# A change to a kernel

A Trainium2 kernel in raw Bass. Each change is traced through the code before it is run; then its result is given, and at the end why.

## The inputs

From the reference program:

~~~python
D_MODEL = 1024
BATCH = 1
SEQ = 256
DEPTH = 2
GRID_W = 64
CTX_LEN = 256
D_FF = ((8 * D_MODEL // 3 + 255) // 256) * 256
HALF_STEP = 0.5
N_MOD = 9
RMS_EPS = 1e-6
NEG_INF = -1e30
CONV_CH = D_MODEL // 4
CONV_K = 3
POOL_CH = D_MODEL // 4
POOL_WINDOWS = (2, 4, 8, 16)
POOL_GROUP = POOL_CH // 4
NA_HEAD_DIM = 64
NA_CH = D_MODEL // 2
NA_HEADS = NA_CH // NA_HEAD_DIM
NA_KH_MAX = 8
NA_KW = 16
NA_QC = 16
NA_KB = NA_QC + NA_KW - 1
D_MIX = CONV_CH + POOL_CH + NA_CH
OFF_B = CONV_CH
OFF_C = 2 * CONV_CH
OFF_P = 3 * CONV_CH
OFF_Q = 3 * CONV_CH + POOL_CH
OFF_K = OFF_Q + NA_CH
OFF_V = OFF_K + NA_CH
D_IN = OFF_V + NA_CH
DEPTH_2 = 1
D_MIX_2 = D_MODEL
RET_HEADS = 4
RET_DK = 128
RET_DV = 128
RET_CHUNK = 128
NSA_HEADS = 8
NSA_KV_GROUPS = 2
NSA_HPG = NSA_HEADS // NSA_KV_GROUPS
NSA_DH = 64
CMP_LEN = 32
CMP_STRIDE = 16
CMP_HID = 256
SEL_BLOCK = 64
SEL_TOPN = 16
WINDOW = 512
Q_BLOCK = 128
FORCED_SCORE = 1e9
ROPE_THETA = 10000.0
PEER_HEADS = 8
PEER_NKEYS = 128
def setup_inputs(seed=0):
    out = dict(first_inputs(seed))
    for name, value in second_inputs(seed + 1).items():
        if name != "x":
            out[name + "_2"] = value
    return out
def setup_inputs(seed=0):
    import zlib
    import numpy as np
    out = dict(_drawn_inputs(seed))
    spreads = {}
    factors = {'b_mod': 3.187,
     'norm_g': 4.059,
     'rpb': 8.0,
     'b_ada_2': 3.094,
     'g_norm_mix_2': 7.786,
     'pe_cmp_k_2': 8.0,
     'pe_cmp_v_2': 7.004,
     'w_cmp_k1_2': 3.443,
     'b_cmp_k1_2': 8.0,
     'w_cmp_k2_2': 3.182,
     'b_cmp_v1_2': 41.377,
     'g_norm_ffn_2': 6.626,
     'g_norm_final_2': 7.736}
    for name, (base, spread) in spreads.items():
        noise = np.random.default_rng([zlib.crc32(name.encode()), seed]).standard_normal(out[name].shape)
        drawn = base * np.exp(spread * noise) if base else spread * noise
        out[name] = __import__('jax').numpy.asarray(drawn.astype(out[name].dtype))
    for name, factor in factors.items():
        out[name] = (out[name] * factor).astype(out[name].dtype)
    return out
~~~

## The kernel

This version passes the check below. Parts that the changes do not touch are left out, as marked.

~~~python
from contextlib import ExitStack
import numpy as np
import concourse.bass as bass
from concourse import mybir
F32 = mybir.dt.float32
F32R = mybir.dt.float32r
U32 = mybir.dt.uint32
ALU = mybir.AluOpType
ACT = mybir.ActivationFunctionType
AX = mybir.AxisListType.X
P = 128
D = 1024
KT = D // P
S = 256
T2 = 2 * S
LAYERS = 2
D_FF = 2816
FT = D_FF // P
N_MOD = 9
LAYER_UNITS = N_MOD * KT // 2
MOD_UNITS = LAYERS * LAYER_UNITS + 6 * KT // 2
# ... lines 22 to 24 left out
NS = 4
UNIT = KT * P
HALF = UNIT // 2
# ... lines 28 to 33 stand in the diff
BIAS_ROWS = 6
R_Q, R_K, N_Q, N_KC, N_KS, N_KW, N_VC, R_G = 0, 4, 8, 12, 13, 14, 15, 16
N_PROJ = 20
# ... lines 37 to 41 left out
PH, TOPK, NK = 8, 16, 128
SLOTS = PH * TOPK
COLS = {}
def _columns():
    at = 0
# ... lines 47 to 56 left out
    at = 0
# ... lines 58 to 63 left out
class Signal:
    def __init__(self, ctx, nc, name):
        self.sem = ctx.enter_context(nc.semaphore(name))
        self.base = 0
    def at(self, n):
        return n + self.base
    def passed(self, n):
        self.base += n
class Stream:
    def __init__(self, ctx, nc, segments):
        self.nc, self.segments = nc, segments
        self.ring = ctx.enter_context(nc.sbuf_tensor("weight_ring", [P, NS, UNIT], F32))
        self.hi = ctx.enter_context(nc.sbuf_tensor("weight_hi", [P, 2, UNIT], F32R))
        self.lo = ctx.enter_context(nc.sbuf_tensor("weight_lo", [P, 2, UNIT], F32R))
        self.loaded = [ctx.enter_context(nc.semaphore(f"unit_loaded{s}")) for s in range(NS)]
        self.rounded = ctx.enter_context(nc.semaphore("unit_rounded"))
        self.split = ctx.enter_context(nc.semaphore("unit_split"))
# ... lines 81 to 85 left out
    def round(self, act, c, j, halves=(0, 1)):
# ... lines 87 to 95 left out
    def subtract(self, dve, c, j, halves=(0, 1)):
# ... lines 97 to 102 left out
    def half(self, pe, c, j, i):
# ... lines 104 to 116 left out
    def load(self, eng, lo, hi):
        hi = min(hi, self.total)
        first = 0
        for src, n in self.segments:
            a, b = max(lo, first), min(hi, first + n)
            if a < b:
                cycles = (b - a) // NS if a >= NS and (b - a) // NS >= 2 else 0
                if cycles:
                    with eng.Fori(0, cycles) as i:
                        for j in range(NS):
                            eng.wait_ge(self.split, 2 * NS * i + 2 * (a + j - NS + 1))
                            eng.dma_start(self.ring[:, (a + j) % NS, :], src[NS * i + (a + j - first)])\
                               .then_inc(self.loaded[(a + j) % NS], 16)
                for g in range(a + NS * cycles, b):
                    if g >= NS:
                        eng.wait_ge(self.split, 2 * (g - NS + 1))
                    eng.dma_start(self.ring[:, g % NS, :], src[g - first]).then_inc(self.loaded[g % NS], 16)
# ... lines 134 to 140 left out
        last = nc.tensor.matmul(out, a_lo, b_hi, start=False, stop=stop and n == len(pairs) - 1)
    return last
def split_activations(nc, hi, lo, x):
# ... lines 144 to 159 stand in the diff
    def __init__(self, ctx, nc, dram):
        def sb(name, shape, dt=F32):
            return ctx.enter_context(nc.sbuf_tensor(name, shape, dt))
        def sig(name):
            return Signal(ctx, nc, name)
        self.nc, self.dram, self.extra = nc, dram, {}
        self.bank = [ctx.enter_context(nc.psum_tensor(f"bank{b}", [P, 512], F32)) for b in range(8)]
        self.x2 = sb("x2", [P, KT, S])
        self.cols = sb("cols", [P, N_COLS])
        self.silu_c = sb("silu_c", [P, KT, 2])
        self.silu_c2 = sb("silu_c2", [P, KT])
        self.mod_sums = sb("mod_sums", [P, MOD_UNITS, 4])
        self.mods = [sb(f"mod{l}", [P, N_MOD * KT, 2]) for l in range(LAYERS)]
        self.gains = [sb(f"gain{l}", [P, 3, KT, 2]) for l in range(LAYERS)]
        self.half_gates = [sb(f"half_gate{l}", [P, 2, KT, 2]) for l in range(LAYERS)]
        self.mod2 = sb("mod2", [P, 6 * KT])
        self.gain2 = sb("gain2", [P, 2, KT])
# ... lines 177 to 193 stand in the diff
        self.iota = sb("iota", [P, P])
        self.split_in = sig("split_in")
        self.ffn_step = sig("ffn_step")
        self.gelu_done = sig("gelu_done")
        self.scored, self.scores_read, self.maxed = sig("scored"), sig("scores_read"), sig("maxed")
        self.exped, self.probs, self.turned = sig("exped"), sig("probs"), sig("turned")
        self.moved, self.mixed = sig("moved"), sig("mixed")
    def col(self, name, at=0, n=None):
        lo, size = COLS[name]
        return self.cols[:, lo + at:lo + (size if n is None else at + n)]
    def take(self, ctx, width, words):
        sb = lambda name, shape, dt: ctx.enter_context(self.nc.sbuf_tensor(f"{name}_{width}", shape, dt))
        self.hi, self.lo = sb("operand_hi", [P, KT, width], F32R), sb("operand_lo", [P, KT, width], F32R)
        self.arena, self.words = sb("arena", [P, words], F32), words
    def take_more(self, ctx, name, words=0, **more):
        sb = lambda n, shape, dt: ctx.enter_context(self.nc.sbuf_tensor(f"{n}_{name}", shape, dt))
        if words:
            self.extension = sb("extension", [P, words], F32)
        for buffer, (shape, dt) in more.items():
            self.extra[buffer] = sb(buffer, shape, dt)
    def part(self, at, *shape):
        n = int(np.prod(shape))
        if at < self.words:
            assert at + n <= self.words
            flat = self.arena[:, at:at + n]
        else:
            flat = self.extension[:, at - self.words:at - self.words + n]
# ... lines 221 to 225 left out
A_X, A_H, A_RSTD = 0, 4096, 8192
# ... lines 227 to 230 left out
A_BIAS = A_V + 2048
A_SC = A_BIAS + NA_H * BIAS_ROWS * GRID
A_PT = A_SC + 2048
# ... lines 234 to 240 stand in the diff
    instruction.then_inc(signal.sem, 1)
    eng.wait_ge(signal.sem, signal.base)
class Norm:
    def __init__(self, chip, x, h, root, rstd, gain, shift, groups, width, split=True):
        self.chip, self.x, self.h, self.root, self.rstd = chip, x, h, root, rstd
# ... lines 246 to 257 stand in the diff
                shift = 0.0 if self.shift is None else self.shift(kt, g)
                last = nc.scalar.activation(self.h[:, kt, lo:hi], self.h[:, kt, lo:hi], ACT.Identity,
                                            bias=shift, scale=self.gain(kt, g))
            last.then_inc(c.h_ready.sem, 1)
    def tensor(self, pe):
        c, nc, t = self.chip, self.chip.nc, self.t
        for kt in range(KT):
            pe.wait_ge(c.squared.sem, c.squared.at(kt + 1))
            last = nc.tensor.matmul(c.bank[7][:, 0:t], c.ones[:, :], self.h[:, kt, 0:t],
                                    start=(kt == 0), stop=(kt == KT - 1))
        last.then_inc(c.summed.sem, 1)
    def vector(self, dve):
        c, nc, t = self.chip, self.chip.nc, self.t
        dve.wait_ge(c.rooted.sem, c.rooted.at(1))
        in_order(dve, c.dve_step, nc.vector.reciprocal(self.rstd[:, 0:t], self.root[:, 0:t]))
        for kt in range(KT):
            nc.vector.tensor_tensor(self.h[:, kt, 0:t], self.x[:, kt, 0:t], self.rstd[:, 0:t], ALU.mult)\
                .then_inc(c.scaled.sem, 1)
            if self.split and kt:
# ... lines 277 to 282 stand in the diff
        first, rest = split_activations(nc, c.hi[:, kt, 0:t], c.lo[:, kt, 0:t], self.h[:, kt, 0:t])
        in_order(dve, c.dve_step, first)
        rest().then_inc(c.split_in.sem, 1)
    def end(self):
        c = self.chip
        c.squared.passed(KT)
        c.summed.passed(1)
        c.rooted.passed(1)
        c.scaled.passed(KT)
# ... lines 292 to 383 stand in the diff
    u0 = layer * LAYER_UNITS
    for b in range(2):
        src = chip.mod_sums[:, u0 + lo * KT // 2:u0 + hi * KT // 2, :].rearrange("p u (g b) -> p u g b", b=2)[:, :, :, b]
        bias = chip.col("b_mod", layer * N_MOD * KT + lo * KT + b, (hi - lo) * KT - b)[:, ::2]
# ... lines 388 to 398 stand in the diff
def finish_mod2(chip, dve):
    nc = chip.nc
    src = chip.mod_sums[:, LAYERS * LAYER_UNITS:MOD_UNITS, 0:2]
    in_order(dve, chip.dve_step, nc.vector.tensor_tensor(
        chip.mod2[:, :].rearrange("p (u b) -> p u b", b=2), src, chip.col("b_ada").rearrange("p (u b) -> p u b", b=2), ALU.add))
# ... lines 404 to 460 stand in the diff
                lambda kt, g: chip.gains[layer][:, i, kt, g:g + 1],
                lambda kt, g: chip.mods[layer][:, 3 * i * KT + kt, g:g + 1],
# ... lines 463 to 490 stand in the diff
                        pe.wait_ge(chip.gated.sem, chip.gated.at(n - 1))
# ... lines 492 to 500 stand in the diff
                    if r >= 2:
                        pe.wait_ge(chip.added.sem, chip.added.at(r - 1))
# ... lines 503 to 517 stand in the diff
                        act.wait_ge(stream.used, stream.used_at(NS * c + (u0 + j)))
# ... lines 519 to 531 stand in the diff
                    stream.subtract(dve, c, u0 + j + 2, [0])
                    if j % 2:
                        g, hi, lo = gate_buf[:, i, 0:t], hid_hi[:, 2 * c + i, 0:t], hid_lo[:, 2 * c + i, 0:t]
                        dve.wait_ge(chip.silu_done.sem, chip.silu_done.at(n + 1))
                        dve.wait_ge(stream.used, stream.used_at(NS * c + (u0 + j)))
                        nc.vector.tensor_tensor(g, g, chip.bank[2 * i + 1][:, 0:t], ALU.mult).then_inc(chip.ffn_step.sem, 1)
                        dve.wait_ge(chip.ffn_step.sem, chip.ffn_step.at(2 * n + 1))
                        first, rest = split_activations(nc, hi, lo, g)
                        first.then_inc(chip.ffn_step.sem, 1)
                        dve.wait_ge(chip.ffn_step.sem, chip.ffn_step.at(2 * n + 2))
# ... lines 542 to 554 stand in the diff
                    dve.wait_ge(stream.used, stream.used_at(u0 + 2 * nh + n))
                    for g, (lo, hi) in enumerate(norm.groups):
                        last = nc.vector.scalar_tensor_tensor(x[:, n, lo:hi], chip.bank[4 + n % 2][:, lo:hi],
                                                              chip.half_gates[layer][:, which, n, g:g + 1], x[:, n, lo:hi],
# ... lines 559 to 572 stand in the diff
    norm.end()
    chip.ffn_step.passed(2 * FT)
# ... lines 575 to 578 left out
def stage_mix_in(chip, stream, layer, last):
    nc, d = chip.nc, chip.dram
    norm = norm1(chip, layer, 1, T2)
    hi, lo = chip.hi, chip.lo
    u, v = chip.part(A_U, 16, T2), chip.part(A_V, 4, 512)
    bias = chip.part(A_BIAS, NA_H * BIAS_ROWS * GRID)
    width = [S if last and n < CH_K else T2 for n in range(16)]
    with nc.Block() as block:
        @block.sync
        def _(sp):
            sp.dma_start(bias, d["rel_bias"][layer]).then_inc(chip.table.sem, 16)
            sp.dma_start(chip.extra["pool_w"][:, :, :], d["pool_w"][layer]).then_inc(chip.table.sem, 16)
            sp.dma_start(chip.extra["pool_inv"][:, :, :], d["pool_inv"]).then_inc(chip.table.sem, 16)
            stream.load_ahead(sp, 20)
        @block.gpsimd
        def _(pool):
            pool.wait_ge(chip.table.sem, chip.table.at(48))
            for half in range(2):
                b = bias[half * GRID:(half + 1) * GRID, :].rearrange("p (r k) -> p r k", k=GRID)
                lo, hi = b[:, :, 0:GRID - 16], b[:, :, 16:GRID]
                in_order(pool, chip.pool_step, nc.gpsimd.affine_select(
                    out=lo, in_=lo, compare_op=ALU.is_ge, fill=NEG, base=8,
                    pattern=[[0, NA_H * BIAS_ROWS], [1, GRID - 16]], channel_multiplier=-1))
                in_order(pool, chip.pool_step, nc.gpsimd.affine_select(
                    out=hi, in_=hi, compare_op=ALU.is_ge, fill=NEG, base=7 - 16,
                    pattern=[[0, NA_H * BIAS_ROWS], [-1, GRID - 16]], channel_multiplier=1))
# ... lines 605 to 636 left out
        def _(dve):
            norm.vector(dve)
            for n in range(20):
                stream.subtract(dve, 0, n + 2)
# ... lines 641 to 806 left out
    for sig in (chip.scored, chip.scores_read, chip.maxed, chip.exped, chip.probs, chip.turned, chip.copied):
# ... lines 808 to 811 left out
def stage_add_product(chip, stream, x, y, gate, groups):
    nc, t = chip.nc, groups[-1][1]
    with nc.Block() as block:
        @block.sync
        def _(sp):
            stream.load_ahead(sp, KT)
        @block.tensor
        def _(pe):
            for n in range(KT):
                if n >= 4:
                    pe.wait_ge(chip.added.sem, chip.added.at(n - 3))
                stream.chunk(pe, 0, n, chip.bank[n % 4][:, 0:t], lambda kt: (chip.hi[:, kt, 0:t], chip.lo[:, kt, 0:t]),
                             ready=chip.split_in if n == 0 else None)
        @block.scalar
        def _(act):
            for kt in range(KT):
                nc.scalar.activation(chip.hi[:, kt, 0:t], y[:, kt, 0:t], ACT.Copy).then_inc(chip.copied.sem, 1)
            for n in range(KT):
                stream.round(act, 0, n + 2)
        @block.vector
        def _(dve):
# ... lines 833 to 836 left out
            for n in range(KT):
                stream.subtract(dve, 0, n + 2, [0])
                dve.wait_ge(stream.used, stream.used_at(n))
                for g, (lo, hi) in enumerate(groups):
                    last = nc.vector.scalar_tensor_tensor(x[:, n, lo:hi], chip.bank[n % 4][:, lo:hi], gate(n, g),
# ... lines 842 to 871 left out
    norm = Norm(chip, chip.part(A_X, KT, T2), chip.x2, chip.part(A_RSTD + 512, 512), chip.part(A_RSTD, 512),
                lambda kt, g: chip.col("final_g", kt, 1), None, [(0, S)], S, split=False)
# ... lines 874 to 884 left out
    norm = norm2(chip, 0, B_T2, B_Y)
    hi, lo, u = chip.hi, chip.lo, chip.part(B_U, N_PROJ, S)
# ... lines 887 to 889 left out
        def _(sp):
            sp.dma_start(chip.part(B_TAB, N_TAB), d["tables"]).then_inc(chip.table.sem, 16)
            for n, k in enumerate("kv"):
                sp.dma_start(chip.part(B_W1 + 4096 * n, 16, 256), d[f"cmp_{k}1"]).then_inc(chip.table.sem, 16)
                sp.dma_start(chip.part(B_W2 + 128 * n, 2, 64), d[f"cmp_{k}2"]).then_inc(chip.table.sem, 16)
            stream.load_ahead(sp, 28)
            sp.wait_ge(chip.table.sem, chip.table.at(80))
# ... lines 897 to 933 left out
        def _(dve):
            norm.vector(dve)
            for n in range(28):
                stream.subtract(dve, 0, n + 2)
# ... lines 938 to 942 left out
    at, n = TAB[name]
# ... lines 944 to 949 left out
        def _(pe):
            for k, (lo, hi) in enumerate(pairs):
                perm = table(chip, "perm128" if lo < ROPE_WIDE else "perm64")
                mm = nc.tensor.matmul(chip.bank[k][:, 0:(hi - lo) * S], perm,
                                      u[:, lo:hi, :].rearrange("p a b -> p (a b)"), start=True, stop=True)
                mm.then_inc(chip.turned.sem, 1)
# ... lines 956 to 1033 left out
    for sig, n in ((chip.scored, 4), (chip.probs, 4), (chip.product, 4), (chip.copied, 2), (chip.summed, 4),
                   (chip.squared, 1), (chip.rooted, 1), (chip.scaled, 1), (chip.silu_done, 1)):
# ... lines 1036 to 1045 left out
    s_c, mask01, add = chip.part(B_C, 16, 16), table(chip, "cmp_mask", 2, 16), table(chip, "cmp_add", 2, 16)
# ... lines 1047 to 1136 left out
    for sig, n in ((chip.gated, 1), (chip.scored, 1), (chip.maxed, 1), (chip.exped, 1), (chip.probs, 1), (chip.product, 5),
                   (chip.silu_done, 4), (chip.copied, 1), (chip.turned, 1)):
# ... lines 1139 to 1248 left out
    for sig in (chip.scored, chip.scores_read, chip.maxed, chip.exped, chip.probs, chip.turned, chip.copied):
# ... lines 1250 to 1254 left out
    norm = norm2(chip, 1, E_SC2, E_H)
# ... lines 1256 to 1259 left out
        def _(sp):
            sp.dma_start(keys, chip.dram["subkeys"]).then_inc(chip.table.sem, 16)
            stream.load_ahead(sp, 16)
# ... lines 1263 to 1293 left out
        def _(dve):
            norm.vector(dve)
            for n in range(16):
                stream.subtract(dve, 0, n + 2)
# ... lines 1298 to 1310 left out
def stage_retrieve(chip):
# ... lines 1312 to 1319 left out
    slots = chip.part(E_N, 3, SLOTS)
# ... lines 1321 to 1329 left out
    with nc.Block() as block:
# ... lines 1331 to 1342 left out
        def _(dve):
# ... lines 1344 to 1374 left out
            for tt in range(2):
# ... lines 1376 to 1385 left out
                for h in range(PH):
                    last = nc.vector.tensor_tensor(
# ... lines 1388 to 1420 left out
            def keep(c, j):
                if j % 2:
                    act.wait_ge(chip.spread.sem, chip.spread.at(HOTS * c + (j + 1)))
                    nc.scalar.activation(weight[:, bass.ds(HOTS * c + (j - 1), 2), :].rearrange("p a b -> p (a b)"),
                                         chip.bank[4 + j // 2][:, 0:2 * P], ACT.Copy).then_inc(chip.kept.sem, 1)
# ... lines 1426 to 1451 left out
    for sig in (chip.maxed, chip.exped, chip.probs, chip.turned, chip.columns_there):
        sig.passed(2)
    for sig in (chip.hot0, chip.spread):
# ... lines 1455 to 1462 left out
    steps = NK
    with nc.Block() as block:
        @block.sync
        def _(sp):
            stream.load_ahead(sp, 2 * steps)
# ... lines 1468 to 1531 left out
def stage_finish(chip, out):
    nc = chip.nc
    o = chip.part(0, 2, D)
    norm = Norm(chip, chip.x2, chip.part(8192, KT, S), chip.part(4096, S), chip.part(4096 + S, S),
                lambda kt, g: chip.col("g_final", kt, 1), None, [(0, S)], S, split=False)
    with nc.Block() as block:
        @block.scalar
        def _(act):
            for n in range(4):
                nc.scalar.activation(o[:, n // 2, (n % 2) * 512:(n % 2 + 1) * 512], chip.bank[4 + n][:, :], ACT.Copy)\
                    .then_inc(chip.copied.sem, 1)
# ... lines 1543 to 1551 left out
        def _(dve):
            for kt in range(KT):
                dve.wait_ge(chip.turned.sem, chip.turned.at(2 * (kt // 2) + 2))
                nc.vector.scalar_tensor_tensor(chip.x2[:, kt, :], chip.bank[kt // 2][:, (kt % 2) * S:(kt % 2 + 1) * S],
                                               chip.mod2[:, 5 * KT + kt:5 * KT + kt + 1], chip.x2[:, kt, :], ALU.mult, ALU.add)
    chip.copied.passed(4)
    chip.turned.passed(KT)
    with nc.Block() as block:
# ... lines 1560 to 1563 left out
        def _(sp):
            sp.wait_ge(chip.h_ready.sem, chip.h_ready.at(KT))
            sp.dma_start(out, norm.h).then_inc(chip.table.sem, 16)
            sp.wait_ge(chip.table.sem, chip.table.at(16))
def build(nc, dram, out):
    with ExitStack() as ctx:
        chip = Chip(ctx, nc, dram)
# ... lines 1571 to 1573 left out
        segments += [(dram["w_second"], 28 + KT + 16), (dram["experts"], 2 * NK)]
        stream = Stream(ctx, nc, segments)
# ... lines 1576 to 1582 stand in the diff
                groups = [(0, S)] if last else [(0, S), (S, T2)]
# ... lines 1584 to 1592 stand in the diff
                with ExitStack() as sublayer:
                    chip.take_more(sublayer, f"mixer{l}", A_MIXER)
                    stage_mix_in(chip, stream, l, last)
                    stage_mix(chip, stream, l, last)
                    stage_add_product(chip, stream, chip.part(A_X, KT, T2), chip.part(A_Y, KT, T2),
# ... lines 1598 to 1604 stand in the diff
            chip.take(second, S, B_WORDS)
            chip.take_more(second, "experts", act_hi=([P, 2, S], F32R), act_lo=([P, 2, S], F32R))
# ... lines 1607 to 1617 left out
def _layout(inp):
    def blocks(w):
        n = w.shape[1]
        return w.reshape(KT, P, n // P, P).transpose(2, 1, 0, 3).reshape(n // P, P, UNIT)
    def rows(w):
# ... lines 1623 to 1632 left out
    for l in range(LAYERS):
        for k in range(2):
            a_b = blocks(inp["ffn_w_in"][l, k])
            w2 = inp["ffn_w_out"][l, k].reshape(FT, P, KT, P)
            n0 = 0
# ... lines 1638 to 1650 left out
    parts = {"cc": cc, "c2": vec(inp["c_2"][0]), "b_mod": vec(inp["b_mod"]), "norm_g": vec(inp["norm_g"]),
# ... lines 1652 to 1723 left out
    dram = {k: nc.dram_tensor(f"in_{k}", v.shape, mybir.dt.from_np(v.dtype), kind="ExternalInput").ap()
            for k, v in arrays.items()}
# ... lines 1726 to 1729 left out
~~~

## The check

Each version is built for the chip and then run in the instruction-level simulator with its race detector on. The run must end, and the outputs must be finite and agree with the reference within bounds. A version can fail by a data race, a semaphore race, a deadlock, NaN or inf, wrong values, a read of memory that it has not written, or a refusal by the build. The simulator fills memory that was never written with NaN and refuses most reads of bytes that still belong to an earlier tile.

## Change 1, to the kernel above

~~~diff
--- before.py
+++ after.py
@@ -28,6 +28,7 @@
 MOD_UNIT = 2 * UNIT
 HIDDEN = (8, 8, 6)
 FFN_UNITS = 2 * FT + KT * len(HIDDEN)
+FIRST_UNITS = 2 * KT // 2
 CH_B, CH_C, CH_POOL, CH_Q, CH_K = 2, 4, 6, 8, 12
 NA_H, DH = 8, 64
 GRID = 64
@@ -144,16 +145,8 @@
     first = nc.vector.tensor_copy(hi, x)
     return first, lambda: nc.vector.tensor_tensor(lo, x, hi.bitcast(F32), ALU.subtract)
 def over_units(eng, n, body):
-    for j in range(min(NS, n)):
-        body(0, j)
-    whole = n // NS
-    if whole > 1:
-        with eng.Fori(1, whole) as c:
-            for j in range(NS):
-                body(c, j)
-    if whole:
-        for j in range(n - whole * NS):
-            body(whole, j)
+    for u in range(n):
+        body(u // NS, u % NS)
 def static(c):
     return isinstance(c, int)
 class Chip:
@@ -177,17 +170,19 @@
         self.ident = sb("ident", [P, P])
         self.ones = sb("ones", [P, P])
         self.eps = sb("eps", [P, 1])
+        self.ones_r = sb("ones_r", [P, 2], F32R)
         self.squared, self.summed, self.rooted = sig("squared"), sig("summed"), sig("rooted")
         self.scaled, self.h_ready = sig("scaled"), sig("h_ready")
         self.dve_step, self.act_step, self.pool_step = sig("dve_step"), sig("act_step"), sig("pool_step")
-        self.table = sig("table")
+        self.table, self.loaded_x, self.constants = sig("table"), sig("loaded_x"), sig("constants")
         self.product, self.copied, self.added = sig("product"), sig("copied"), sig("added")
         self.silu_done, self.gated = sig("silu_done"), sig("gated")
         self.mod_loaded = [sig("mod_loaded0"), sig("mod_loaded1")]
         self.hot0, self.hot1, self.spread, self.kept = sig("hot0"), sig("hot1"), sig("spread"), sig("kept")
         self.columns_there = sig("columns_there")
         self.mod_first = [sig(f"mod_first{n}") for n in range(4)]
-        self.mod_step, self.mod_summed, self.mod_diag = sig("mod_step"), sig("mod_summed"), sig("mod_diag")
+        self.mod_step, self.mod_summed = sig("mod_step"), sig("mod_summed")
+        self.mod_rounded, self.mod_split = sig("mod_rounded"), sig("mod_split")
         self.nmax, self.rsum = sb("nmax", [P, 4]), sb("rsum", [P, 4])
         self.gates = sb("gates", [P, 2, 24])
         self.nmax4, self.rsum4 = sb("nmax4", [P, 4, 2]), sb("rsum4", [P, 4, 2])
@@ -234,7 +229,8 @@
 A_POOL = A_PT + 2048
 A_MIXER = A_POOL + 2048 - A_WORDS
 A_MOD = A_WORDS
-A_GATE = A_MOD + 2 * MOD_UNIT + 1024 + 4 * P
+A_ACC = A_MOD + 4 * MOD_UNIT
+A_GATE = A_ACC + 2 * 1024
 A_FFN = A_GATE + 2 * T2 - A_WORDS
 def in_order(eng, signal, instruction):
     signal.passed(1)
@@ -246,12 +242,17 @@
         self.gain, self.shift, self.groups, self.t = gain, shift, groups, width
         self.split = split
     def scalar(self, act):
+        self.scalar_root(act)
+        self.scalar_scale(act)
+    def scalar_root(self, act):
         c, nc, t = self.chip, self.chip.nc, self.t
         for kt in range(KT):
             nc.scalar.activation(self.h[:, kt, 0:t], self.x[:, kt, 0:t], ACT.Square).then_inc(c.squared.sem, 1)
         act.wait_ge(c.summed.sem, c.summed.at(1))
         nc.scalar.activation(self.root[:, 0:t], c.bank[7][:, 0:t], ACT.Sqrt, bias=self.chip.eps[:, 0:1], scale=1.0 / D)\
             .then_inc(c.rooted.sem, 1)
+    def scalar_scale(self, act):
+        c, nc = self.chip, self.chip.nc
         for kt in range(KT):
             act.wait_ge(c.scaled.sem, c.scaled.at(kt + 1))
             for g, (lo, hi) in enumerate(self.groups):
@@ -277,6 +278,16 @@
                 self.parts(dve, kt - 1)
         if self.split:
             self.parts(dve, KT - 1)
+    def vector_root(self, dve):
+        c, nc, t = self.chip, self.chip.nc, self.t
+        dve.wait_ge(c.rooted.sem, c.rooted.at(1))
+        in_order(dve, c.dve_step, nc.vector.reciprocal(self.rstd[:, 0:t], self.root[:, 0:t]))
+        for kt in range(KT):
+            nc.vector.tensor_tensor(self.h[:, kt, 0:t], self.x[:, kt, 0:t], self.rstd[:, 0:t], ALU.mult)\
+                .then_inc(c.scaled.sem, 1)
+    def vector_parts(self, dve):
+        for kt in range(KT):
+            self.parts(dve, kt)
     def parts(self, dve, kt):
         c, nc, t = self.chip, self.chip.nc, self.t
         dve.wait_ge(c.h_ready.sem, c.h_ready.at(kt + 1))
@@ -292,92 +303,176 @@
         c.h_ready.passed(KT)
         if self.split:
             c.split_in.passed(KT)
-def stage_setup(chip, stream):
+def stage_start(chip, stream, norm):
     nc, d = chip.nc, chip.dram
+    units, slots = FIRST_UNITS, 4
     x = chip.part(A_X, KT, T2)
+    w = [chip.part(A_MOD + MOD_UNIT * i, MOD_UNIT) for i in range(slots)]
+    sums = chip.part(A_GATE, 2, 256)
     with nc.Block() as block:
         @block.sync
         def _(sp):
             sp.dma_start(chip.cols[:, :], d["cols"]).then_inc(chip.table.sem, 16)
-            sp.dma_start(x, d["x"]).then_inc(chip.table.sem, 16)
+            sp.dma_start(x, d["x"]).then_inc(chip.loaded_x.sem, 16)
+            sp.wait_ge(chip.mod_first[0].sem, 32)
             stream.load(sp, 0, NS)
-            sp.wait_ge(chip.table.sem, 32)
         @block.gpsimd
         def _(pool):
+            for l in range(slots):
+                pool.dma_start(w[l], d["w_mods"][l]).then_inc(chip.mod_first[l].sem, 16)
             nc.gpsimd.memset(chip.ones[:, :], 1.0)
+            nc.gpsimd.memset(chip.ones_r[:, :].bitcast(F32), 1.0)
             nc.gpsimd.memset(chip.eps[:, :], EPS)
             in_order(pool, chip.pool_step, nc.gpsimd.memset(chip.ident[:, :], 0.0))
-            in_order(pool, chip.pool_step, nc.gpsimd.affine_select(
+            nc.gpsimd.affine_select(
                 out=chip.ident[:, :], in_=chip.ident[:, :], compare_op=ALU.not_equal, fill=1.0, base=0,
-                pattern=[[-1, P]], channel_multiplier=1))
+                pattern=[[-1, P]], channel_multiplier=1).then_inc(chip.constants.sem, 1)
+            for l in range(slots, units):
+                pool.wait_ge(chip.mod_summed.sem, l - slots + 1)
+                pool.dma_start(w[l % slots], d["w_mods"][l]).then_inc(chip.mod_first[l % slots].sem, 16)
+        @block.tensor
+        def _(pe):
+            def turn(l):
+                pe.wait_ge(chip.copied.sem, l + 1)
+                for b in range(2):
+                    last = nc.tensor.transpose(chip.bank[2][:, 4 * l + 2 * b:4 * l + 2 * b + 2],
+                                               sums[0:2, l % 2, b * P:(b + 1) * P], chip.ident[0:2, 0:2])
+                last.then_inc(chip.turned.sem, 1)
+            pe.wait_ge(chip.constants.sem, 1)
+            norm.tensor(pe)
+            pe.wait_ge(chip.act_step.sem, 1)
+            for l in range(units):
+                pe.wait_ge(chip.mod_first[l % slots].sem, 16 * (l // slots + 1))
+                if l >= 2:
+                    pe.wait_ge(chip.copied.sem, l - 1)
+                for kt in range(KT):
+                    last = nc.tensor.matmul(chip.bank[l % 2][0:2, 0:256], chip.silu_c[:, kt, :],
+                                            w[l % slots][:, kt * 256:(kt + 1) * 256], start=(kt == 0), stop=(kt == KT - 1))
+                last.then_inc(chip.mod_summed.sem, 1)
+                if l:
+                    turn(l - 1)
+            turn(units - 1)
         @block.scalar
         def _(act):
-            act.wait_ge(chip.table.sem, 32)
+            act.wait_ge(chip.table.sem, 16)
             nc.scalar.activation(chip.silu_c[:, :, :].rearrange("p a b -> p (a b)"), chip.col("cc"), ACT.Silu)\
                 .then_inc(chip.act_step.sem, 1)
-            nc.scalar.activation(chip.silu_c2[:, :], chip.col("c2"), ACT.Silu).then_inc(chip.act_step.sem, 1)
-            act.wait_ge(chip.act_step.sem, 2)
+            nc.scalar.activation(chip.silu_c2[:, :], chip.col("c2"), ACT.Silu)
+            act.wait_ge(chip.loaded_x.sem, 16)
+            act.wait_ge(chip.constants.sem, 1)
+            norm.scalar_root(act)
+            for l in range(units):
+                act.wait_ge(chip.mod_summed.sem, l + 1)
+                if l >= 2:
+                    act.wait_ge(chip.turned.sem, l - 1)
+                nc.scalar.activation(sums[0:2, l % 2, :], chip.bank[l % 2][0:2, 0:256], ACT.Copy)\
+                    .then_inc(chip.copied.sem, 1)
             for j in range(2):
                 stream.round(act, 0, j)
         @block.vector
         def _(dve):
+            dve.wait_ge(chip.loaded_x.sem, 16)
+            norm.vector_root(dve)
+            dve.wait_ge(chip.turned.sem, units)
+            for b in range(2):
+                dst = chip.mod_sums[:, 0:units, :].rearrange("p u (g b) -> p u g b", b=2)[:, :, :, b]
+                src = chip.bank[2][:, 0:4 * units].rearrange("p (u b g) -> p u b g", b=2, g=2)[:, :, b, :]
+                last = nc.vector.tensor_copy(dst, src)
+            in_order(dve, chip.dve_step, last)
+            finish_mod(chip, dve, 0, 0, 2)
             for j in range(2):
                 stream.subtract(dve, 0, j)
-    chip.table.passed(32)
-    chip.act_step.passed(2)
+    chip.table.passed(16)
+    chip.act_step.passed(1)
+    chip.mod_summed.passed(units)
+    chip.copied.passed(units)
+    chip.turned.passed(units)
 class Modulation:
-    def __init__(self, chip, first, n, groups, at=A_MOD):
-        self.chip, self.first, self.n, self.groups = chip, first, n, groups
+    def __init__(self, chip, first, n, groups, early=0):
+        self.chip, self.first, self.n, self.groups, self.early = chip, first, n // 2, groups, early
         self.steps = KT * groups
-        self.w = chip.part(at, 2, MOD_UNIT)
-        self.acc = chip.part(at + 2 * MOD_UNIT, 2, 512)
-        self.diag = chip.part(at + 2 * MOD_UNIT + 1024, 2 * groups, P)
-    def load(self, eng):
-        c = self.chip
-        for l in range(2):
-            eng.dma_start(self.w[:, l, :], c.dram["w_mods"][self.first + l]).then_inc(c.mod_loaded[l].sem, 16)
-        with eng.Fori(1, self.n // 2) as i:
+        self.blocks = 4 * groups
+        self.w = chip.part(A_MOD, 2, 2 * MOD_UNIT).rearrange("p s (u k n) -> p s u k n", u=2, k=KT)
+        self.acc = chip.part(A_ACC, 2, 2, 512)
+        self.hi, self.lo = chip.extra["mod_hi"], chip.extra["mod_lo"]
+    def gpsimd(self, pool):
+        c, nc = self.chip, self.chip.nc
+        def load(i, j):
+            for u in range(2):
+                src = c.dram["w_mods"][2 * (2 * i + j) + (self.first + u)].rearrange("p (k n) -> p k n", k=KT)
+                pool.dma_start(self.w[:, j, u, :, :], src).then_inc(c.mod_loaded[j].sem, 16)
+        def take(i, j):
+            d = 2 * i + j
+            pool.wait_ge(c.mod_rounded.sem, c.mod_rounded.at(d + 1))
+            if d:
+                pool.wait_ge(c.mod_summed.sem, c.mod_summed.at(d))
+            n = 512 * self.groups
+            nc.gpsimd.tensor_tensor(self.lo[:, 0:n], self.flat(j), self.hi[:, 0:n].bitcast(F32), ALU.subtract)\
+                .then_inc(c.mod_split.sem, 1)
+        for j in range(2):
+            load(0, j)
+        def both(i):
             for j in range(2):
-                eng.wait_ge(c.mod_step.sem, c.mod_step.at(2 * self.steps * i + self.steps * (j - 1)))
-                eng.dma_start(self.w[:, j, :], c.dram["w_mods"][2 * i + (self.first + j)]).then_inc(c.mod_loaded[j].sem, 16)
-    def accumulate(self, dve, i, j, l, lo=0, hi=KT):
+                pool.wait_ge(c.mod_step.sem, c.mod_step.at(self.steps * (2 * i + j + 1)))
+                load(i + 1, j)
+                take(i, j)
+        for i in range(self.n // 2 - 1):
+            both(i)
+        for j in range(2):
+            take(self.n // 2 - 1, j)
+    def flat(self, j):
+        return self.acc[:, j, 0:self.groups, :].rearrange("p g n -> p (g n)")
+    def accumulate(self, dve, i, j, quarter):
         c, nc = self.chip, self.chip.nc
-        if lo == 0:
-            dve.wait_ge(c.mod_loaded[j].sem, c.mod_loaded[j].at(16 * i + 16))
-        for kt in range(lo, hi):
+        d = 2 * i + j
+        if quarter == 0:
+            dve.wait_ge(c.mod_loaded[j].sem, c.mod_loaded[j].at(32 * i + 32))
+            if i:
+                dve.wait_ge(c.mod_split.sem, c.mod_split.at(d - 1))
+        for kt in (2 * quarter, 2 * quarter + 1):
             for g in range(self.groups):
-                w, acc = self.w[:, j, kt * 256:(kt + 1) * 256], self.acc[:, j, g * 256:(g + 1) * 256]
+                w = self.w[:, j, :, kt, :]
+                acc = self.acc[:, j, g, :].rearrange("p (u n) -> p u n", u=2)
                 scale = c.silu_c[:, kt, g:g + 1] if self.groups == 2 else c.silu_c2[:, kt:kt + 1]
                 if kt == 0:
                     ins = nc.vector.tensor_scalar(acc, w, scale, None, ALU.mult)
                 else:
-                    dve.wait_ge(c.mod_step.sem, c.mod_step.at(self.steps * l + ((kt - 1) * self.groups + g + 1)))
+                    dve.wait_ge(c.mod_step.sem, c.mod_step.at(self.steps * d + ((kt - 1) * self.groups + g + 1)))
                     ins = nc.vector.scalar_tensor_tensor(acc, w, scale, acc, ALU.mult, ALU.add)
                 ins.then_inc(c.mod_step.sem, 1)
-    def sum(self, pe, j, l):
+    def round(self, act, d, j):
         c, nc = self.chip, self.chip.nc
-        pe.wait_ge(c.mod_step.sem, c.mod_step.at(self.steps * l + self.steps))
-        n = 256 * self.groups
-        nc.tensor.matmul(c.bank[6 + j][:, 0:n], c.ones[:, :], self.acc[:, j, 0:n], start=True, stop=True)\
-            .then_inc(c.mod_summed.sem, 1)
-    def keep(self, dve, j, l):
+        act.wait_ge(c.mod_step.sem, c.mod_step.at(self.steps * (d + 1)))
+        if d:
+            act.wait_ge(c.mod_summed.sem, c.mod_summed.at(d))
+        nc.scalar.activation(self.hi[:, 0:512 * self.groups], self.flat(j), ACT.Copy).then_inc(c.mod_rounded.sem, 1)
+    def sum(self, pe, d):
         c, nc = self.chip, self.chip.nc
-        blocks = 2 * self.groups
-        if not (static(l) and l == 0):
-            dve.wait_ge(c.mod_diag.sem, c.mod_diag.at(2 * l))
-        dve.wait_ge(c.mod_summed.sem, c.mod_summed.at(l + 1))
-        nc.vector.tensor_tensor(self.diag, c.bank[6 + j][:, 0:blocks * P].rearrange("p (b m) -> p b m", m=P),
-                                c.ident[:, :].unsqueeze(1).to_broadcast([P, blocks, P]), ALU.mult).then_inc(c.mod_diag.sem, 1)
-        dve.wait_ge(c.mod_diag.sem, c.mod_diag.at(2 * l + 1))
-        nc.vector.tensor_reduce(c.mod_sums[:, l + self.first, 0:blocks], self.diag, AX.X, ALU.add)\
-            .then_inc(c.mod_diag.sem, 1)
+        pe.wait_ge(c.mod_split.sem, c.mod_split.at(d + 1))
+        for n in range(self.blocks):
+            at = 2 * self.blocks * d + 2 * n
+            out = c.bank[6 + (d < self.early)][:, at:at + 2]
+            b = slice(n * P, (n + 1) * P)
+            nc.tensor.matmul(out, self.hi[:, b], c.ones_r[:, :], start=True, stop=False)
+            last = nc.tensor.matmul(out, self.lo[:, b], c.ones_r[:, :], start=False, stop=True)
+        last.then_inc(c.mod_summed.sem, 1)
+    def collect(self, dve, lo, hi):
+        c, nc = self.chip, self.chip.nc
+        dve.wait_ge(c.mod_summed.sem, c.mod_summed.at(hi))
+        for g in range(self.groups):
+            src = c.bank[6 + (lo < self.early)][:, 2 * self.blocks * lo:2 * self.blocks * hi].rearrange("p (d g u b x) -> p d g u b x",
+                                                                                    g=self.groups, u=2, b=2, x=2)[:, :, g, :, :, 0]
+            dst = c.mod_sums[:, self.first + 2 * lo:self.first + 2 * hi, 2 * g:2 * g + 2]\
+                .rearrange("p (d u) b -> p d u b", u=2)
+            last = nc.vector.tensor_copy(dst, src)
+        in_order(dve, c.dve_step, last)
     def end(self):
         c = self.chip
         for s in c.mod_loaded:
-            s.passed(16 * (self.n // 2))
+            s.passed(32 * (self.n // 2))
         c.mod_step.passed(self.steps * self.n)
-        c.mod_summed.passed(self.n)
-        c.mod_diag.passed(2 * self.n)
+        for s in (c.mod_rounded, c.mod_split, c.mod_summed):
+            s.passed(self.n)
 def finish_mod(chip, dve, layer, lo, hi):
     nc = chip.nc
     mod, gain, half_gate = chip.mods[layer], chip.gains[layer], chip.half_gates[layer]
@@ -388,11 +483,12 @@
         last = nc.vector.tensor_tensor(mod[:, lo * KT + b:hi * KT:2, :], src,
                                        bias.unsqueeze(2).to_broadcast([P, (hi - lo) * KT // 2, 2]), ALU.add)
     in_order(dve, chip.dve_step, last)
-    for i in range(lo // 3, hi // 3):
-        g = chip.col("norm_g", (layer * 3 + i) * KT, KT).unsqueeze(2).to_broadcast([P, KT, 2])
-        last = nc.vector.scalar_tensor_tensor(gain[:, i, :, :], mod[:, (3 * i + 1) * KT:(3 * i + 2) * KT, :],
-                                              1.0, g, ALU.add, ALU.mult)
-        if i != 1:
+    for i in range(3):
+        if lo <= 3 * i + 1 < hi:
+            g = chip.col("norm_g", (layer * 3 + i) * KT, KT).unsqueeze(2).to_broadcast([P, KT, 2])
+            last = nc.vector.scalar_tensor_tensor(gain[:, i, :, :], mod[:, (3 * i + 1) * KT:(3 * i + 2) * KT, :],
+                                                  1.0, g, ALU.add, ALU.mult)
+        if i != 1 and lo <= 3 * i + 2 < hi:
             last = nc.vector.tensor_scalar(half_gate[:, i // 2, :, :], mod[:, (3 * i + 2) * KT:(3 * i + 3) * KT, :],
                                            0.5, None, ALU.mult)
     in_order(dve, chip.dve_step, last)
@@ -404,57 +500,6 @@
     for i, g in enumerate(("g_mix", "g_ffn")):
         in_order(dve, chip.dve_step, nc.vector.scalar_tensor_tensor(
             chip.gain2[:, i, :], chip.mod2[:, (3 * i + 1) * KT:(3 * i + 2) * KT], 1.0, chip.col(g), ALU.add, ALU.mult))
-def stage_first_mod(chip):
-    nc, units, slots = chip.nc, 3 * KT // 2, 4
-    w = [chip.part(at + MOD_UNIT * i, MOD_UNIT) for at in (A_H, A_MOD) for i in range(2)]
-    rows = chip.part(A_GATE, 2, 256)
-    with nc.Block() as block:
-        @block.gpsimd
-        def _(pool):
-            for l in range(units):
-                if l >= slots:
-                    pool.wait_ge(chip.mod_summed.sem, chip.mod_summed.at(l - slots + 1))
-                pool.dma_start(w[l % slots], chip.dram["w_mods"][l]).then_inc(chip.mod_first[l % slots].sem, 16)
-        @block.tensor
-        def _(pe):
-            def turn(l):
-                pe.wait_ge(chip.copied.sem, chip.copied.at(l + 1))
-                for b in range(2):
-                    last = nc.tensor.transpose(chip.bank[2][:, 4 * l + 2 * b:4 * l + 2 * b + 2],
-                                               rows[0:2, l % 2, b * P:(b + 1) * P], chip.ident[0:2, 0:2])
-                last.then_inc(chip.turned.sem, 1)
-            for l in range(units):
-                pe.wait_ge(chip.mod_first[l % slots].sem, chip.mod_first[l % slots].at(16 * (l // slots + 1)))
-                if l >= 2:
-                    pe.wait_ge(chip.copied.sem, chip.copied.at(l - 1))
-                for kt in range(KT):
-                    last = nc.tensor.matmul(chip.bank[l % 2][0:2, 0:256], chip.silu_c[:, kt, :],
-                                            w[l % slots][:, kt * 256:(kt + 1) * 256], start=(kt == 0), stop=(kt == KT - 1))
-                last.then_inc(chip.mod_summed.sem, 1)
-                if l:
-                    turn(l - 1)
-            turn(units - 1)
-        @block.scalar
-        def _(act):
-            for l in range(units):
-                act.wait_ge(chip.mod_summed.sem, chip.mod_summed.at(l + 1))
-                if l >= 2:
-                    act.wait_ge(chip.turned.sem, chip.turned.at(l - 1))
-                nc.scalar.activation(rows[0:2, l % 2, :], chip.bank[l % 2][0:2, 0:256], ACT.Copy)\
-                    .then_inc(chip.copied.sem, 1)
-        @block.vector
-        def _(dve):
-            dve.wait_ge(chip.turned.sem, chip.turned.at(units))
-            for b in range(2):
-                dst = chip.mod_sums[:, 0:units, :].rearrange("p u (g b) -> p u g b", b=2)[:, :, :, b]
-                src = chip.bank[2][:, 0:4 * units].rearrange("p (u b g) -> p u b g", b=2, g=2)[:, :, b, :]
-                last = nc.vector.tensor_copy(dst, src)
-            in_order(dve, chip.dve_step, last)
-            finish_mod(chip, dve, 0, 0, 3)
-    for signal in chip.mod_first:
-        signal.passed(16 * units // slots)
-    for signal in (chip.mod_summed, chip.copied, chip.turned):
-        signal.passed(units)
 def norm1(chip, layer, i, width):
     groups = [(0, S), (S, T2)][:width // S]
     return Norm(chip, chip.part(A_X, KT, T2), chip.part(A_H, KT, T2), chip.part(A_RSTD + 512, 512), chip.part(A_RSTD, 512),
@@ -463,28 +508,30 @@
                 groups, width)
 def take_for_ffn(chip, ctx, name):
     part = ([P, max(HIDDEN), T2], F32R)
-    chip.take_more(ctx, name, A_FFN, hidden_hi=part, hidden_lo=part)
-def stage_ffn(chip, stream, layer, which, width, work=None, finish=None):
+    mod = ([P, 1024], F32R)
+    chip.take_more(ctx, name, A_FFN, hidden_hi=part, hidden_lo=part, mod_hi=mod, mod_lo=mod)
+def stage_ffn(chip, stream, layer, which, width, work=None, finish=None, gate_first=False, normed=False):
     nc, t = chip.nc, width
     norm = norm1(chip, layer, 2 * which, width)
     x = chip.part(A_X, KT, T2)
     hid_hi, hid_lo = chip.extra["hidden_hi"], chip.extra["hidden_lo"]
     gate_buf = chip.part(A_GATE, 2, T2)
-    beside = {None: (0, 0, 0), FT + 2: (0, 0, 2), FT + KT: (3, 3, 2)}[work.n if work else None]
+    beside = {None: (0, 0, 0), 12: (0, 0, 1), 16: (2, 2, 1)}[work.n if work else None]
     parts, u = [], 0
     for i, n in enumerate(HIDDEN):
-        parts.append((sum(HIDDEN[:i]), n, u, i * KT, sum(beside[:i]), beside[i]))
+        parts.append((sum(HIDDEN[:i]), n, u, i * KT, sum(HIDDEN[:i]) // 2 + sum(beside[:i]), beside[i]))
         u += 2 * n + KT
     with nc.Block() as block:
         @block.sync
         def _(sp):
             stream.load_ahead(sp, FFN_UNITS)
         if work:
-            block.gpsimd(work.load)
+            block.gpsimd(work.gpsimd)
         @block.tensor
         def _(pe):
-            norm.tensor(pe)
-            for n0, nh, u0, r0, extra, more in parts:
+            if not normed:
+                norm.tensor(pe)
+            for n0, nh, u0, r0, d0, more in parts:
                 def up(c, j):
                     n, half = 2 * c + (n0 + j // 2), j % 2
                     if half == 0 and not (static(c) and n < 2):
@@ -492,9 +539,9 @@
                     first = static(c) and u0 + NS * c + j == 0
                     stream.chunk(pe, c, u0 + j, chip.bank[2 * (j // 2) + half][:, 0:t],
                                  lambda kt: (chip.hi[:, kt, 0:t], chip.lo[:, kt, 0:t]), ready=chip.split_in if first else None)
-                    l = n + extra
-                    if work and half and not (static(c) and l == 0):
-                        work.sum(pe, (n0 + extra + j // 2 - 1) % 2, l - 1)
+                    d = c + d0
+                    if work and j == 3 and d:
+                        work.sum(pe, d - 1)
                 over_units(pe, 2 * nh, up)
                 for n in range(KT):
                     r = r0 + n
@@ -503,15 +550,15 @@
                     stream.chunk(pe, 0, u0 + 2 * nh + n, chip.bank[4 + n % 2][:, 0:t],
                                  lambda kt: (hid_hi[:, kt, 0:t], hid_lo[:, kt, 0:t]), n=nh,
                                  ready=None if n else chip.gated, before=n0)
-                    if n % 3 == 1 and n // 3 < more:
-                        l = n0 + nh + extra + n // 3
-                        work.sum(pe, (l - 1) % 2, l - 1)
-            if work:
-                work.sum(pe, (work.n - 1) % 2, work.n - 1)
+                    d = d0 + nh // 2 + n // 4
+                    if work and n % 4 == 3 and (n // 4 < more or d == work.n):
+                        work.sum(pe, d - 1)
         @block.scalar
         def _(act):
-            norm.scalar(act)
-            for n0, nh, u0, r0, extra, more in parts:
+            if not normed:
+                norm.scalar_root(act)
+            norm.scalar_scale(act)
+            for n0, nh, u0, r0, d0, more in parts:
                 def silu(c, j):
                     stream.round(act, c, u0 + j + 2, [0])
                     if j % 2 == 0:
@@ -519,13 +566,22 @@
                         nc.scalar.activation(gate_buf[:, j // 2, 0:t], chip.bank[2 * (j // 2)][:, 0:t], ACT.Silu)\
                             .then_inc(chip.silu_done.sem, 1)
                     stream.round(act, c, u0 + j + 2, [1])
+                    d = c + d0
+                    if work and j == 1 and d:
+                        work.round(act, d - 1, (d - 1) % 2)
                 over_units(act, 2 * nh, silu)
                 for n in range(KT):
                     stream.round(act, 0, u0 + 2 * nh + n + 2)
+                    d = d0 + nh // 2 + n // 4
+                    if work and n % 4 == 1 and (n // 4 < more or d == work.n):
+                        work.round(act, d - 1, (d - 1) % 2)
         @block.vector
         def _(dve):
-            norm.vector(dve)
-            for n0, nh, u0, r0, extra, more in parts:
+            if normed:
+                norm.vector_parts(dve)
+            else:
+                norm.vector(dve)
+            for n0, nh, u0, r0, d0, more in parts:
                 def gate(c, j):
                     i = j // 2
                     n = 2 * c + (n0 + i)
@@ -542,13 +598,13 @@
                         rest().then_inc(chip.gated.sem, 1)
                         stream.subtract(dve, c, u0 + j + 2, [1])
                     if work:
-                        e, l = n0 + extra + i, n + extra
-                        work.accumulate(dve, c + e // 2, e % 2, l, KT // 2 * (j % 2), KT // 2 * (j % 2 + 1))
-                        if j % 2 and not (static(c) and l == 0):
-                            work.keep(dve, (e - 1) % 2, l - 1)
+                        work.accumulate(dve, (d0 + c) // 2, (d0 + c) % 2, j)
                     if j % 2 == 0:
                         stream.subtract(dve, c, u0 + j + 2, [1])
                 over_units(dve, 2 * nh, gate)
+                if gate_first and n0 == 0:
+                    work.collect(dve, 0, KT // 4)
+                    finish_mod(chip, dve, 0, 2, 3)
                 for n in range(KT):
                     r = r0 + n
                     stream.subtract(dve, 0, u0 + 2 * nh + n + 2, [0])
@@ -559,14 +615,11 @@
                                                               ALU.mult, ALU.add)
                     last.then_inc(chip.added.sem, 1)
                     stream.subtract(dve, 0, u0 + 2 * nh + n + 2, [1])
-                    if n % 3 < 2 and n // 3 < more:
-                        l = n0 + nh + extra + n // 3
-                        work.accumulate(dve, l // 2, l % 2, l, KT // 2 * (n % 3), KT // 2 * (n % 3 + 1))
-                        if n % 3 == 1:
-                            work.keep(dve, (l - 1) % 2, l - 1)
+                    d = d0 + nh // 2 + n // 4
+                    if n // 4 < more:
+                        work.accumulate(dve, d // 2, d % 2, n % 4)
             if work:
-                work.keep(dve, (work.n - 1) % 2, work.n - 1)
-                dve.wait_ge(chip.mod_diag.sem, chip.mod_diag.at(2 * work.n))
+                work.collect(dve, KT // 4 if gate_first else 0, work.n)
                 finish(dve)
     if work:
         work.end()
@@ -1576,7 +1629,6 @@
         with ExitStack() as first:
             chip.take(first, T2, A_WORDS)
             chip.take_more(first, "pooling", pool_w=([P, 2, P], F32), pool_inv=([P, 2, S], F32))
-            stage_setup(chip, stream)
             for l in range(LAYERS):
                 last = l == LAYERS - 1
                 width = S if last else T2
@@ -1584,9 +1636,10 @@
                 with ExitStack() as sublayer:
                     take_for_ffn(chip, sublayer, f"ffn{l}0")
                     if l == 0:
-                        stage_first_mod(chip)
-                        work = Modulation(chip, 12, 30, 2)
-                        stage_ffn(chip, stream, l, 0, T2, work, lambda dve: finish_mod(chip, dve, 0, 3, 9))
+                        stage_start(chip, stream, norm1(chip, 0, 0, T2))
+                        work = Modulation(chip, FIRST_UNITS, 32, 2, early=KT // 4)
+                        stage_ffn(chip, stream, l, 0, T2, work, lambda dve: finish_mod(chip, dve, 0, 3, 9),
+                                  gate_first=True, normed=True)
                     else:
                         work = Modulation(chip, 72, 24, 1)
                         stage_ffn(chip, stream, l, 0, T2, work, lambda dve: finish_mod2(chip, dve))
@@ -1598,7 +1651,7 @@
                                       lambda n, g: chip.mods[l][:, 5 * KT + n, g:g + 1], groups)
                 with ExitStack() as sublayer:
                     take_for_ffn(chip, sublayer, f"ffn{l}1")
-                    work = Modulation(chip, 42, 30, 2) if l == 0 else None
+                    work = Modulation(chip, 40, 32, 2) if l == 0 else None
                     stage_ffn(chip, stream, l, 1, width, work, lambda dve: finish_mod(chip, dve, 1, 0, 9))
             stage_final_norm(chip)
         with ExitStack() as second:
~~~

### Trace

1. Hunks in order.
   - `FIRST_UNITS` = 8.
   - `over_units` is fully unrolled.
   - New `ones_r`, `loaded_x`, `constants`, `mod_rounded` and `mod_split`; `mod_diag` goes.
   - `A_ACC` is new and `A_GATE` moves.
   - `Norm` gains split root and scale halves.
   - `stage_start` replaces setup and `stage_first_mod`, using banks 0, 1, 2 and 7.
   - `Modulation` works on unit pairs, with the subtraction on GpSimd, F32R sums and banks 6/7.
   - `finish_mod` gets new ranges.
   - `stage_ffn` gets new `beside`, `gate_first` and `normed`.
   - `build` passes new firsts and counts.

2. Coverage of `mod_sums`. Start fills units 0..7. Work one has `first=8` and n = 32//2 = 16 pairs, giving 8..39. Work two gives 40..71, and work three 72..95 in 12 pairs. `finish_mod(0,0,2)` reads 0..7. `finish_mod(0,2,3)` reads 8..11, which are pairs 0 and 1. `(0,3,9)` reads 12..35, and layer 1 reads 36..71. Every unit is written before it is read.

3. `finish_mod` branches. (0,2) makes gain 0 only. (2,3) makes half gate 0 only, since `2 <= 2 < 3`. (3,9) makes gains 1 and 2 and half gate 2. Each call reassigns `last` before the second `in_order`, so no instruction gets two increments. The columns written at (2,3) are disjoint from the shift columns that ScalarE reads.

4. Space. The FFN extension is 8192 + 2048 + 1024 = 11264 words, 45056 bytes. Hidden buffers take 32768 bytes and `mod_hi`/`mod_lo` 8192. Stream buffers take 32768, `x2` 8192, operands 32768, pooling 3072 and printed small tensors about 5.5 KB. If the arena ends at `A_RSTD + 1024` it is 36864 bytes. That gives about 205200 bytes before `cols`. `A_WORDS` and `N_COLS` are left out, so no exact total can be formed. The Trainium skill's SBUF page puts the usable size near 208 KiB, 212992 bytes, so an overflow does not follow.

5. `stage_start` memory. Four slots of 2048 words fill `A_MOD..A_ACC`, and `sums` sits at `A_GATE`. Weights no longer lie in `A_H`, which the norm now writes. Does any read precede its constant? PE waits `constants` ≥ 1 before using `ones` and `ident`, and ScalarE waits it before `eps`. The increment is on GpSimd's `affine_select`, behind the memsets, and the ident dependency has its own `in_order`. `ones_r` is first read in a later block.

6. `stage_start` waits. Pool's l=4 waits `mod_summed` ≥ 1, and l=7 waits ≥ 4. SP waits `mod_first[0]` ≥ 32, met by l=0 and l=4, and l=4 does not depend on the weight stream. PE runs the norm sum first; ScalarE squares after x lands; DVE waits `rooted`. At l=2 PE waits `copied` ≥ 1, and ScalarE waits `turned` ≥ 1, which follows PE's sum 1. The final `turned` is 8. No cycle appears. The bases passed (table 16, act_step 1, and 8 each) equal the increments.

7. The dropped `act_step` ≥ 2 wait covered `silu_c2`. Its first reader is layer 1's modulation, many blocks and ScalarE handshakes later. The removed SP `table` wait is replaced by ScalarE's waits on `table` and `loaded_x`. DVE reads `cols` only after `turned`, which descends from ScalarE's `copied`.

8. Norm across blocks. Root and scaling increment `squared`, `summed`, `rooted` and `scaled` in start; `norm.end()` runs once in `stage_ffn`. `scalar_scale` therefore waits `scaled.at(1..8)` on an unchanged base, already met. `vector_parts` waits `h_ready` made in that block. Gain 0 and shift 0 were finished in start.

9. Pair schedule for 16: beside (2,2,1) gives d0 = 0, 6, 12. Up takes 0..3, 6..9, 12..14; down takes 4,5, then 10,11, then 15. PE sums 0..2, then 3 and 4 in the first down, 5 at the next c=0, and so on. Sum 14 is at n=3, and sum 15 at n=7 through `d == work.n`. ScalarE rounds follow the same indices. For 12: d0 = 0, 4, 8, ups give 0..10 and down gives 11. Sum 3 comes at part 1's c=0, and sum 11 last. No index is skipped or doubled.

10. Buffer reuse. Does `acc[j]` get overwritten under its readers? For d=2, quarter 0 waits `mod_split.at(1)`. Pool's take 0 waited `mod_rounded.at(1)`, so both readers are done. `hi` is rewritten for d after `mod_summed.at(d)`, where PE had waited for Pool's split. `lo` is guarded by the same `mod_summed` wait. Weight slot j is reloaded after `mod_step` reaches 16·(d+1). Two DMAs add 32, DVE waits 32i+32, and `end` passes 256.

11. Deadlock in the FFN? ScalarE at (c,1) waits for pair d−1's accumulation, done by DVE at (c−1,3). There DVE needs units through 4c+1, already rounded before (c,1). PE's sum d−1 at (c,3) needs Pool's take, which needs that ScalarE round. At `gate_first`, `mod_summed.at(2)` was produced at (2,3). All these edges point backward.

12. PSUM. With 8 blocks a pair uses 16 columns; d=15 ends at 256. Pairs 0 and 1 go to bank 7 and the rest to bank 6. `collect(0,2)` reads bank 7 while PE may write bank 6. Bank 6 is read only after all sums. Later FFNs have early=0, leaving bank 7 to the norm. The skill's PSUM page says a starting matmul clears bits over the bank, not data. Each hi/lo group closes before the next opens, so finished columns keep their values.

13. Layout. `flat` orders g, u, 256, hence blocks (g,u,b); `collect` unpacks `(d g u b x)` and writes `2g:2g+2`, the `(g b)` order that `finish_mod` reads. Hi plus lo times ones gives the former sum at full precision.

14. Operands. GpSimd touches SBUF only. PE takes F32R on both sides. `ones_r` is filled through an F32 bitcast; 1.0 is exact, but whether the builder objects to that producer is not stated, and the Trainium skill does not say. `part(A_ACC, 2, 2, 512)` uses three free dimensions, and the lines that shape it are left out.

15. Unrolling passes integers c above 0. Printed tests such as `static(c) and n < 2` compute n correctly.

16. The forecast is a pass. The riskiest new access is DVE's mid-FFN read of pair sums, closed by `bank[6 + (d < self.early)]` and `mod_summed.at(hi)`. The remaining doubt is a build refusal over space or the F32R ones.

Verdict before the run: it passes the check (chance of passing: 79 in 100).

### Result

The version passed the check. It also gave the right result on a Trainium2 chip.

## Why change 1 passed

A near version failed with a data race:

~~~text
PsumBankConflict: PSUM bank conflict (core 0): DVE READ(bank6) and the earlier PE WRITE(bank6) both use PSUM bank 6, partitions 0-31, and nothing orders them: the earlier instruction is PE instruction #520 and engine DVE is only synchronized with PE instructions through #504.
Prior Instruction I-938 :  PE Matmult out=[dt.float32@bank6_set+46:[[512, 128], [1, 2]]] in=[dt.float32r@ones_r_set:[[2, 128], [1, 2]], dt.float32r@mod_lo_ffn00_set+896:[[1024, 128], [1, 128]]] start_tensor_calc=False stop_tensor_calc=True tile_size=(128, 128) tile_position=(0, 0)  update:S[mod_summed]++1
[cut]
~~~

From that version to this one:

~~~diff
--- before.py
+++ after.py
@@ -389,6 +389,6 @@
     chip.turned.passed(units)
 class Modulation:
-    def __init__(self, chip, first, n, groups):
-        self.chip, self.first, self.n, self.groups = chip, first, n // 2, groups
+    def __init__(self, chip, first, n, groups, early=0):
+        self.chip, self.first, self.n, self.groups, self.early = chip, first, n // 2, groups, early
         self.steps = KT * groups
         self.blocks = 4 * groups
@@ -451,5 +451,6 @@
         pe.wait_ge(c.mod_split.sem, c.mod_split.at(d + 1))
         for n in range(self.blocks):
-            out = c.bank[6][:, bass.ds(2 * self.blocks * d + 2 * n, 2)]
+            at = 2 * self.blocks * d + 2 * n
+            out = c.bank[6 + (d < self.early)][:, at:at + 2]
             b = slice(n * P, (n + 1) * P)
             nc.tensor.matmul(out, self.hi[:, b], c.ones_r[:, :], start=True, stop=False)
@@ -460,5 +461,5 @@
         dve.wait_ge(c.mod_summed.sem, c.mod_summed.at(hi))
         for g in range(self.groups):
-            src = c.bank[6][:, 2 * self.blocks * lo:2 * self.blocks * hi].rearrange("p (d g u b x) -> p d g u b x",
+            src = c.bank[6 + (lo < self.early)][:, 2 * self.blocks * lo:2 * self.blocks * hi].rearrange("p (d g u b x) -> p d g u b x",
                                                                                     g=self.groups, u=2, b=2, x=2)[:, :, g, :, :, 0]
             dst = c.mod_sums[:, self.first + 2 * lo:self.first + 2 * hi, 2 * g:2 * g + 2]\
@@ -1637,5 +1638,5 @@
                     if l == 0:
                         stage_start(chip, stream, norm1(chip, 0, 0, T2))
-                        work = Modulation(chip, FIRST_UNITS, 32, 2)
+                        work = Modulation(chip, FIRST_UNITS, 32, 2, early=KT // 4)
                         stage_ffn(chip, stream, l, 0, T2, work, lambda dve: finish_mod(chip, dve, 0, 3, 9),
                                   gate_first=True, normed=True)
~~~

The easiest place to break is the new mid-FFN read. After the first up loop DVE runs `work.collect(dve, 0, KT // 4)`, which waits only for `mod_summed.at(2)`. PE issues `work.sum(pe, d - 1)` with d = 3 at c = 3, j = 3, and nothing makes DVE wait for it.

The near version kept every pair in bank 6. Its message names the matmul at column 46. With 16 columns a pair, 46 = 16·2 + 2·7, the last block of pair 2. DVE's read for pairs 0 and 1 uses columns 0 to 31, so the bytes are disjoint, yet the bank is shared. The printed part of the message does not name the read's columns, but the read must be this first `collect`: the named matmul is in the first FFN (`mod_lo_ffn00`), and the only other DVE read of bank 6 there, the last `collect`, waits for `mod_summed.at(16)` and so for that matmul.

Here `c.bank[6 + (d < self.early)]` with `early=KT // 4` = 2 puts pairs 0 and 1 in bank 7 and pairs 2 to 15 in bank 6. `collect` picks the same bank through `lo < self.early`. Bank 6 is read only by the last collect, after `mod_summed.at(16)`. The norm sum, which also uses bank 7, is in other blocks. The rule, that two engines may not touch one bank and quadrant unordered even at different addresses, is the PSUM skill page's and the message's.

The trace in hindsight. The forecast was right. Step 12 decided it: it put `collect(0,2)` on bank 7 while PE may write bank 6, and step 16 named that read as the riskiest. Recounted: d0 = 0, 6, 12 and 0, 4, 8; 16 columns a pair ending at 256; 32·8 = 256 passed per load semaphore; an 11264-word extension, 45056 bytes. The pass settles two open doubts for this build: the space total in step 4, which rested on left-out `A_WORDS` and `N_COLS`, and the `ones_r` producer and the `part` shape in step 14, the latter on left-out lines.

To carry over. When a change adds an early read of results from a PSUM bank that TensorE is still filling, compare the semaphore value waited for with the last write PE may already have issued to that bank. Disjoint columns do not help; a separate bank or a later wait does.
